# A change to a kernel

A Trainium2 kernel in raw Bass. Each change is traced through the code before it is run; then its result is given, and at the end why.

## The inputs

From the reference program:

~~~python
D_MODEL = 1024
BATCH = 1
SEQ = 256
DEPTH = 2
N_A_LAYERS = DEPTH // 2
N_B_LAYERS = DEPTH - N_A_LAYERS
GLA_HEADS = 4
GLA_KEY_DIM = D_MODEL // 2
GLA_VAL_DIM = D_MODEL
GLA_HK = GLA_KEY_DIM // GLA_HEADS
GLA_HV = GLA_VAL_DIM // GLA_HEADS
GLA_GATE_RANK = 16
GLA_GATE_NORM = 16.0
GLA_CHUNK = 64
A_PROJ = 2 * GLA_KEY_DIM + 2 * GLA_VAL_DIM + GLA_GATE_RANK
SWA_HEAD_DIM = 64
SWA_Q_HEADS = D_MODEL // SWA_HEAD_DIM
SWA_GROUP = 8
SWA_KV_HEADS = SWA_Q_HEADS // SWA_GROUP
WINDOW = 128
BLOCK = 128
KV_PROJ = 2 * SWA_KV_HEADS * SWA_HEAD_DIM
REL_BUCKETS = 32
REL_MAX_DIST = 128
D_FF = 4 * D_MODEL
EPS = 1e-6
NEG = -1e30
DEPTH_2 = 1
GRID_W = 64
HEAD_DIM_A = 128
N_Q_HEADS_A = 8
N_KV_HEADS_A = 2
ROPE_THETA = 10000.0
Q_BLOCK = 128
HEAD_DIM_B = 64
N_HEADS_PER_DIL = 4
DIL_PAIRS = ((128, 1), (512, 4), (2048, 16))
N_HEADS_B = N_HEADS_PER_DIL * len(DIL_PAIRS)
BAND_BLOCK = 64
N_REL_BUCKETS = 32
REL_MAX_DIST_2 = 1024
D_FF_2 = 4 * D_MODEL
D_PLE = 256
NORM_EPS = 1e-6
def setup_inputs(seed=0):
    out = dict(first_inputs(seed))
    for name, value in second_inputs(seed + 1).items():
        if name != "x":
            out[name + "_2"] = value
    return out
def setup_inputs(seed=0):
    import zlib
    import numpy as np
    out = dict(_drawn_inputs(seed))
    spreads = {}
    factors = {'a_onorm': 5.153,
     'kv_norm': 8.0,
     'b_sinks': 6.324,
     'ln_mlp': 3.58,
     'ln_final': 2.669,
     'norm_mix_g_2': 4.493,
     'b_gate_2': 8.0,
     'q_norm_g_2': 8.0,
     'k_norm_g_2': 8.0,
     'norm_ple_g_2': 62.84,
     'norm_mlp_g_2': 3.688}
    for name, (base, spread) in spreads.items():
        noise = np.random.default_rng([zlib.crc32(name.encode()), seed]).standard_normal(out[name].shape)
        drawn = base * np.exp(spread * noise) if base else spread * noise
        out[name] = __import__('jax').numpy.asarray(drawn.astype(out[name].dtype))
    for name, factor in factors.items():
        out[name] = (out[name] * factor).astype(out[name].dtype)
    return out
~~~

## The kernel

This version passes the check below. Parts that the changes do not touch are left out, as marked.

~~~python
from contextlib import ExitStack
import concourse.bass as bass
from concourse import mybir
import numpy as np
ALU = mybir.AluOpType
ACT = mybir.ActivationFunctionType
F32 = mybir.dt.float32
F32R = mybir.dt.float32r
I32 = mybir.dt.int32
AX = mybir.AxisListType.X
T, D, FF = 256, 1024, 4096
EPS = 1e-6
# ... lines 13 to 15 left out
    def then_inc(self, *a):
        return self
# ... lines 18 to 29 left out
        self.n, self.used, self.held, self.met, self.before = {}, {}, {}, {}, {}
# ... lines 31 to 34 left out
    def up(self, name, key=0, step=1):
        self.n[name] = self.n.get(name, 0) + step
        self.value[name, key] = (name, self.n[name])
        return self.sem(name), step
    def up_dma(self, name, key=0):
        return self.up("d_" + name, key, 16)
    def at(self, name, key=0):
        if not self.counted:
            return self.value.get((name, key), (name, 0))
        return self.value[name, key]
    def dma(self, name, key=0):
        return self.at("d_" + name, key)
    def due(self, who, *events):
        for name, v in events:
            if v and self.met.get((who, name), 0) < v:
                self.met[who, name] = v
                yield self.sem(name), v
# ... lines 52 to 72 left out
    def emptied(self, tile):
        return self.sem("ps%d_read" % (self.tile[tile][0] if tile in self.tile else 0)), 1
# ... lines 75 to 77 left out
    def empty(self, tile):
        b, n, _ = self.tile.get(tile, (0, 0, 0))
        return "ps%d_read" % b, n
# ... lines 81 to 94 left out
class Views:
    def __init__(self, S, A):
# ... lines 97 to 112 left out
        self.qt, self.kt, self.kd = M[:, 4096:5120], M[:, 5120:6144], M[:, 6144:7168]
# ... lines 114 to 182 left out
def tensor_program(pe, K, V):
# ... lines 184 to 197 left out
    def due(*events):
        return K.due("pe", *events)
# ... lines 200 to 240 left out
    def block(src, kt, n):
        j = turn["block"]
        turn["block"] += 1
        if not K.counted:
            K.blocks.append((src, kt, n))
        hi = V.hi[:, j % NS, 0:kt * n].rearrange("p (k n) -> p k n", k=kt)
        lo = V.lo[:, j % NS, 0:kt * n].rearrange("p (k n) -> p k n", k=kt)
        return j, hi, lo
    def gemm_a(name, w, c0, n, xT, ready, hook=None, after=None):
        kt = xT[0].shape[1]
        for f in range(0, n, 256):
            m = min(256, n - f)
            j, hi, lo = block(w[:, c0 + f:c0 + f + m], kt, m)
# ... lines 254 to 266 left out
            else:
                for i in range(0, m, 128):
                    mi = min(128, m - i)
                    t = weights_stand(b[0:mi, 2 * i:2 * i + 256], j, hi, lo, slice(i, i + mi), xT, range(kt), ready,
# ... lines 271 to 310 left out
    def gemm_b(name, w, c0, n, xT, ready, pairs=None, short=()):
        xT = xT if isinstance(xT[0], list) else [k_tiles(part) for part in xT]
        kt = len(xT[0])
        for f in range(0, n, 512):
            m = min(512, n - f)
            per = min(kt, SLOT // m)
            bs = acc_pair() if pairs is None else [2 * pairs, 2 * pairs + 1]
            bank = {}
            for k0 in range(0, kt, per):
                j, hi, lo = block(w[k0 * 128:(k0 + per) * 128, c0 + f:c0 + f + m], per, m)
                for c in range(2):
# ... lines 322 to 325 left out
                    t = weights_move(bank[c][:, 0:mc], j, hi, lo, slice(0, mc), xT, slice(c * 128, c * 128 + 128),
                                     range(k0, k0 + per), k0, ready, k0 == 0, k0 + per == kt)
                    if k0 + per == kt:
# ... lines 329 to 331 left out
                if k0 + per == kt:
# ... lines 333 to 337 left out
        K.value[name, key] = K.at("w_used", turn["block"] - 1)
# ... lines 339 to 414 left out
    def mlp(l, up, down, s, after):
# ... lines 416 to 419 left out
        def down_chunk(c4):
            up_parts = [k_tiles(part) for part in uT[c4 % 2]]
            for kk in range(2):
                k0 = c4 * 4 + kk * 2
                j, hi, lo = block(down[k0 * 128:k0 * 128 + 256, :], 2, D)
                for n in range(2):
                    for c in range(2):
                        if k0 == 0:
                            dn[n, c] = take(("dn", l, n, c), 2 * c + n)
                        t = weights_move(dn[n, c], j, hi, lo, slice(n * 512, n * 512 + 512), up_parts,
                                         slice(c * 128, c * 128 + 128), range(kk * 2, kk * 2 + 2), kk * 2,
# ... lines 431 to 433 left out
        def last_chunk(c4):
            blocks, up_parts = [], [k_tiles(part) for part in uT[c4 % 2]]
            for kk in range(2):
                k0 = c4 * 4 + kk * 2
                blocks.append(block(down[k0 * 128:k0 * 128 + 256, :], 2, D))
            for n, c in ((0, 0), (0, 1), (1, 0), (1, 1)):
# ... lines 440 to 442 left out
                for kk, (j, hi, lo) in enumerate(blocks):
                    t = weights_move(dn[n, c], j, hi, lo, nl, up_parts, sl, range(kk * 2, kk * 2 + 2), kk * 2,
                                     lambda k: K.at("u_lo", (l, 2 * c4 + 1)), False, kk == 1)
                    if (n, c) == (1, 1) and kk == 0:
# ... lines 447 to 472 left out
    kt_, qt, VV, AT = V.kt, V.qt, V.V, V.AT
# ... lines 474 to 518 left out
    def attn_gla():
        for h2 in range(2):
            tile = ("at", h2)
            b = take(tile, misc())
            for w in due(K.at("kt"), K.at("qt")):
# ... lines 524 to 534 left out
        for h in range(4):
            t = mm(b[:, h * 128:h * 128 + 128], V.kx[:, h, :, :].rearrange("p c t -> p (c t)"),
                   V.qx[:, h, :, :].rearrange("p c t -> p (c t)"), True, True)
        t.then_inc(*K.filled(("ax",)))
        b = take(("ac",), misc())
        for h2 in range(2):
            for c2 in range(2):
                for j in range(2):
                    a = (2 * h2 + j) * 256 + c2 * 128
                    n = (2 * h2 + c2) * 64
                    t = mm(b[64 * j:64 * j + 64, n:n + 64], V.kd[:, a:a + 64], qt[:, a + 64:a + 128], True, True)
        t.then_inc(*K.filled(("ac",)))
        yield
        for c2, h2 in ((0, 0), (1, 0), (0, 1), (1, 1)):
            tile = ("o", c2, h2)
            b = take(tile, misc())
            for w in due(K.empty(("at", 1)), K.empty(("ax",)), K.empty(("ac",)),
                         *[K.empty(("v", 512 * h2, c)) for c in range(2)]):
                pe.wait_ge(*w)
            for j in range(2):
                h = 2 * h2 + j
                out, cols = b[:, j * 256:j * 256 + 256], slice(h * 256, h * 256 + 256)
                t = mm(out, AT[:, h * 256 + c2 * 128:h * 256 + c2 * 128 + 128], VV[:, c2, cols], True, c2 == 0)
                if c2:
                    t = mm(out, V.AX[:, h * 128:h * 128 + 128], VV[:, 0, cols], False, True)
            t.then_inc(*K.filled(tile))
            if c2:
                yield
    attn = attn_gla()
    def k_and_v():
        yield from g
        yield from gemm_b(("v",), W, 1024, 1024, hT, h_ready(0))
    def gates_and_scores():
        yield from gates()
        yield
        for _ in range(3):
            next(attn)
            yield
    run_all((k_and_v(), 1), (gates_and_scores(), 1))
    gg = gemm_b(("gt",), W, 2048, 1024, hT, h_ready(0))
    for _ in range(6):
        next(gg)
        next(attn, None)
    next(gg)
    turn_parts("to", V.O, 0, K.at("gated", 0))
    run_all((gg, 1))
    last_use("hT_free", 1)
    project("pa", A["a_w_out"][0], 1, "to", lambda: turn_parts("to", V.O, 1, K.at("gated", 1)))
    mlp(0, A["w_up"][0], A["w_down"][0], 1, 2)
    last_use("mlp_end", 0)
    kvT, oT = yT, yT
    jq, hq, lq = block(A["b_w_q"][0][:, 0:256], 8, 256)
    jk, hk, lk = block(A["w_kv"], 8, 256)
    cols = [slice(0, 128), slice(128, 256)]
    q_bank = take(("q2",), 6)
    k_bank = take(("kk",), 7)
    def q_part(i, ks):
        return weights_stand(q_bank[:, 256 * i:256 * i + 256], jq, hq, lq, cols[i], hT, ks, h_ready(2),
                             i == 0 and ks[0] == 0, ks[-1] == 7)
    def kv_part(i, ks):
        return weights_stand((v_bank if i else k_bank)[:, 0:256], jk, hk, lk, cols[i], kvT, ks,
                             lambda k: K.empty(("nt", 2, k // 2)), ks[0] == 0, ks[-1] == 7)
    q_part(0, range(4))
    norm_rest(2)
    q_part(1, range(4))
    kv_part(0, range(4))
    v_bank = take(("vt",), 3)
    kv_part(1, range(4))
    q_part(0, range(4, 8))
    t = q_part(1, range(4, 8))
    t.then_inc(*K.filled(("q2",)))
    K.value["w_used", jq] = K.full(("q2",))
    rows_scale(2)
    kv_part(0, range(4, 8)).then_inc(*K.filled(("kk",)))
    kv_part(1, range(4, 8)).then_inc(*K.filled(("vt",)))
    K.value["w_used", jk] = K.full(("vt",))
    def q_ready(p):
        return K.empty(("q2",) if p < 2 else ("q", p))
    def scores(p):
        tile = ("sc", p)
# ... lines 615 to 621 stand in the diff
            mm(w_[:, j, 0:128], V.QT[r0:r0 + 64, p, 0:128], V.KT[r0:r0 + 64, kv, 0:128], True, True)
            t = mm(w_[:, j, 128:384], V.QT[r0:r0 + 64, p, 128:256], V.KT[r0:r0 + 64, kv, :], True, True)
        t.then_inc(*K.filled(tile))
    def turned(p):
        tile = ("pt", p)
        s = V.sw_s(p)
        take(tile, 6, 7)
        b = K.pair(tile, 384)
        for h in (1, 0):
            for w in due(K.at("sw_p", (p, h))):
                pe.wait_ge(*w)
            for n in range(3):
                t = tr(b[:, h, n * 128:n * 128 + 128], s[:, h, n * 128:n * 128 + 128])
        t.then_inc(*K.filled(tile))
    def values(p):
        tile = ("pv", p)
        v = V.sw_v(p)
        kv = p // 4
        w_ = take(tile, 2 + p % 2)[:, 0:256]
        for w in due(K.empty(("pt", p)), K.empty(("kv",))):
            pe.wait_ge(*w)
        v0, v1 = V.VW[:, 0, 64 * kv:64 * kv + 64], V.VW[:, 1, 64 * kv:64 * kv + 64]
        rows = [slice(0, 64), slice(64, 128)]
        for h in range(2):
            mm(w_[rows[h], 0:128], v0, v[:, h, 0:128], True, True)
        for h in range(2):
            mm(w_[rows[h], 128:256], v0, v[:, h, 128:256], True, False)
        for h in range(2):
            t = mm(w_[rows[h], 128:256], v1, v[:, h, 256:384], False, True)
        t.then_inc(*K.filled(tile))
    def v_turned():
        b = take(("kv",), 2)
        for w in due(K.empty(("vt",))):
            pe.wait_ge(*w)
        for c in range(2):
            t = tr(b[:, c * 128:c * 128 + 128], V.VT[:, c * 128:c * 128 + 128])
        t.then_inc(*K.filled(("kv",)))
    def window():
        scores(0)
        yield
        scores(1)
        v_turned()
        for i in range(1, 10):
            yield
            if i < 7:
                scores(i + 1)
            if i < 9:
                turned(i - 1)
            if i > 1:
                values(i - 2)
    def q_products():
        for f in (256, 512, 768):
            j, hi, lo = block(A["b_w_q"][0][:, f:f + 256], 8, 256)
            for i in range(2):
                tile = ("q", f // 128 + i)
                b = take(tile, 4 + i)
                t = weights_stand(b[:, 0:256], j, hi, lo, cols[i], hT, range(8), h_ready(2), True, True)
                t.then_inc(*K.filled(tile))
                yield
            K.value["w_used", j] = K.full(tile)
    def projection():
        w, o_parts = A["b_w_out"][0], [k_tiles(part) for part in oT]
        for k0, n in ((0, 0), (0, 1), (4, 0), (4, 1)):
            j, hi, lo = block(w[k0 * 128:k0 * 128 + 512, 512 * n:512 * n + 512], 4, 512)
            for c in range(2):
                tile = ("pr", n, c)
                if k0 == 0:
                    take(tile, 4 * (1 - n) + c)
                if (k0, n, c) == (4, 1, 1):
                    norm_early(3)
                t = weights_move(K.bank(tile), j, hi, lo, slice(0, 512), o_parts, slice(c * 128, c * 128 + 128),
                                 range(k0, k0 + 4), k0, lambda k: K.empty(("pv", k)), k0 == 0, k0 == 4)
                if k0:
                    t.then_inc(*K.filled(tile))
                elif c:
                    t.then_inc(*K.up("w_used", j))
                yield
            if k0:
                K.value["w_used", j] = K.full(("pr", n, 1))
    mix = window()
# ... lines 702 to 781 left out
    def fu_turned(h):
# ... lines 783 to 787 left out
        for kt in range(2):
            for c in range(2):
                t = tr(b[:, kt * 256 + c * 128:kt * 256 + c * 128 + 128],
                       s[:, c * 256 + kt * 128:c * 256 + kt * 128 + 128])
        t.then_inc(*K.filled(tile))
    def fu_values(h):
# ... lines 794 to 798 left out
        for kt in range(2):
            t = mm(b[:, 0:256], V.QA[:, kt, 1280 + (h // 4) * 128:1408 + (h // 4) * 128],
                   p[:, kt * 256:kt * 256 + 256], kt == 0, kt == 1)
# ... lines 802 to 913 left out
def vector_program(dve, K, V):
# ... lines 915 to 919 left out
    def due(*events):
        return K.due("dve", *events)
# ... lines 922 to 933 left out
    def lows_to(n):
        while block["lo"] < min(n, len(K.blocks)):
            j = block["lo"]
            block["lo"] += 1
            _, kt, m = K.blocks[j]
            r, h, l = V.raw[:, j % 3, 0:kt * m], V.hi[:, j % NS, 0:kt * m], V.lo[:, j % NS, 0:kt * m]
            half = kt * m // 2
# ... lines 941 to 959 left out
    def gemm_b(n, kt, evac):
        for f in range(0, n, 512):
            m = min(512, n - f)
            per = min(kt, SLOT // m)
            for k0 in range(0, kt, per):
                take()
                for c in range(2):
                    if k0 + per == kt:
# ... lines 968 to 1060 left out
    def mlp(l, s, after):
        state = {"n": 0, "late": []}
        def fill(n):
            tile = ("up", l, n // 2 * 2, n % 2 * 256)
# ... lines 1065 to 1084 left out
        def down_chunk():
            for kk in range(2):
# ... lines 1087 to 1122 left out
    bc, e1, qt, kt_, kd, O, AT = V.bc, V.e1, V.qt, V.kt, V.kd, V.O, V.AT
# ... lines 1124 to 1165 left out
    def gates():
# ... lines 1167 to 1212 left out
        tt(kt_, kt_, V.kT, ALU.mult).then_inc(*K.up("kt"))
# ... lines 1214 to 1229 left out
    def attn_gla():
        for h2 in range(2):
            tile = ("at", h2)
            for w in due(K.full(tile), K.at("at_zero"), K.dma("msk")):
                dve.wait_ge(*w)
            for n in range(4):
                t = dve.copy_predicated(AT[:, h2 * 512 + n * 128:h2 * 512 + n * 128 + 128], S["mask"][:, :],
                                        K.bank(tile)[:, n * 128:n * 128 + 128])
            t.then_inc(*K.emptied(tile))
        yield
        yield
        yield
        for c2, h2 in ((0, 0), (1, 0), (0, 1), (1, 1)):
            for w in due(K.empty(("o", c2, h2))):
                dve.wait_ge(*w)
            for j in range(2):
                h = 2 * h2 + j
                n = h * 2 + c2
                s = O[:, c2, h * 256:h * 256 + 256]
                for w in due(*([ev["sq"]] if "sq" in ev else [])):
                    dve.wait_ge(*w)
                ev["sq"] = step(dve.tensor_tensor_reduce(S["sq"][:, 0:256], s, s, 1.0, 0.0, ALU.mult, ALU.add,
                                                         st[:, 8 + n:9 + n]))
                K.value["o_ssq", 0] = ev["sq"]
            if c2:
                yield
        yield
        for w in due(K.at("o_rstd"), K.dma("bc", 3)):
            dve.wait_ge(*w)
        for h in range(4):
            for c in range(2):
                s = O[:, c, h * 256:h * 256 + 256]
                t = stt(s, s, st[:, 24 + h * 2 + c:25 + h * 2 + c], S["onorm"], ALU.mult, ALU.mult)
        ev["on"] = step(t)
        yield
    attn = attn_gla()
    def k_and_v():
        yield from g
        yield from gemm_b(1024, 8, lambda f, m, c: None)
    def gates_and_scores():
        yield from gates()
        yield
        for _ in range(3):
            next(attn)
            yield
    def gated(half):
        f = 512 * half
        for w in due(ev["on"], K.empty(("gt", f, 0)), K.empty(("gt", f, 1))):
            dve.wait_ge(*w)
        for c in range(2):
            s = O[:, c, f:f + 512]
            t = tt(s, s, V.GT[:, c, f:f + 512], ALU.mult)
        t.then_inc(*K.up("gated", half))
    run_all((k_and_v(), 1), (gates_and_scores(), 1))
    gg = gemm_b(1024, 8, ev_gate)
    for _ in range(6):
        next(gg)
        next(attn, None)
    gated(0)
    early()
    turn_parts("to", 0, None)
    next(gg)
    run_all((gg, 1))
    gated(1)
    project("pa", 1, lambda: turn_parts("to", 1, None))
    mlp(0, 1, 2)
    m_free = K.empty(("dn", 0, 1, 1))
    oT = yT
    kv_lows(0, 1)
    take()
    norm_rest(2)
    squares(2, *xs_free(2), *all_x(K, 2))
    kv_lows(2, 3)
    diagonals(2)
    for w in due(K.full(("rbt", 2))):
        dve.wait_ge(*w)
    dve.tensor_copy(RB[:, 0:256], K.bank(("rbt", 2))[:, 0:256]).then_inc(*K.emptied(("rbt", 2)))
    for w in due(K.full(("kk",)), m_free, *rb(2)):
        dve.wait_ge(*w)
    for g in range(2):
# ... lines 1310 to 1316 stand in the diff
    def soft(p):
        pp = K.pair(("sc", p), 384)
        s, c = V.sw_s(p), cc(p)
        for w in due(K.full(("sc", p)), K.dma("bias1", 7), *rb(2), *([K.full(("pt", p - 3))] if p >= 3 else [])):
            dve.wait_ge(*w)
        stt(s[:, :, 0:128], pp[:, :, 0:128], st[:, 6:7], V.BS[:, 2 * p:2 * p + 2, 128:256], ALU.mult, ALU.add)
        stt(s[:, :, 128:384], pp[:, :, 128:384], st[:, 7:8], V.BS[:, 2 * p:2 * p + 2, :], ALU.mult,
            ALU.add).then_inc(*K.emptied(("sc", p)))
        for w in due(K.empty(("sc", p))):
            dve.wait_ge(*w)
        dve.tensor_reduce(c[:, 0:2], s[:, :, 0:128], AX, ALU.max, negate=True)
        d = step(dve.tensor_reduce(c[:, 2:4], s[:, :, 128:384], AX, ALU.max, negate=True))
        nskb = S["nsink"][:, 2 * p:2 * p + 2].rearrange("p (a h) -> p a h", a=1).broadcast_to([128, 2, 2])
        for w in due(d, K.at("nsink")):
            dve.wait_ge(*w)
        tt(c[:, 4:8].rearrange("p (b h) -> p b h", b=2), c[:, 0:4].rearrange("p (b h) -> p b h", b=2), nskb,
           ALU.min).then_inc(*K.up("sw_max", p))
    def shares(p):
        s, c = V.sw_s(p), cc(p)
        for w in due(K.at("sw_exp", p)):
            dve.wait_ge(*w)
        d = step(tt(c[:, 20:24], c[:, 12:16], c[:, 16:20], ALU.add))
        for w in due(d):
            dve.wait_ge(*w)
        d = step(dve.reciprocal(c[:, 24:28], c[:, 20:24]))
        for w in due(d):
            dve.wait_ge(*w)
        for h in (1, 0):
            ts(s[:, h, 0:128], s[:, h, 0:128], c[:, 24 + h:25 + h], None, ALU.mult, None)
            ts(s[:, h, 128:384], s[:, h, 128:384], c[:, 26 + h:27 + h], None, ALU.mult, None).then_inc(
                *K.up("sw_p", (p, h)))
    def lows(p):
        for w in due(K.at("pv_hi", p)):
            dve.wait_ge(*w)
        tt(oT[1][:, p, :], K.bank(("pv", p))[:, 0:256], oT[0][:, p, :].bitcast(F32), ALU.subtract).then_inc(
# ... lines 1352 to 1362 stand in the diff
        for _ in range(n):
            yield
            take()
            yield
    mix = window()
    for _ in halves(3):
        next(mix)
    at = 0
    for _ in halves(4):
        next(mix, None)
        at += 1
        if at == 8:
            norm_early(3)
        if at > 4:
            n, c = (at - 5) // 2, (at - 5) % 2
            add_x(("pr", n, c), n, c)
        if at == 6:
            early()
    mlp(1, 3, 4)
    products_a = gemm_b(1536, 8, lambda f, m, c: None)
    next(products_a)
    norm_rest(4)
    next(products_a)
    early()
    squares("4a", *xs_free(4), *all_x(K, 4))
    for w in due(K.at("rstd", "4a"), K.dma("lnf"), K.full(("nt", 4, 3))):
        dve.wait_ge(*w)
    for c in range(2):
        for n in range(2):
            sl = slice(n * 512, n * 512 + 512)
            t = stt(x[:, c, sl], x[:, c, sl], st[:, 32 + c:33 + c], M[:, n * 512:n * 512 + 512], ALU.mult, ALU.mult)
    t.then_inc(*K.up("x_lnf"))
    squares("4b", K.at("x_lnf"))
    run_all((products_a, 1))
    diagonals(4)
    rows_scale(4)
    def ev_k(f):
        tile = ("kb", f)
        for w in due(K.full(tile), K.at("x_lnf"), *rb(4)):
            dve.wait_ge(*w)
        tt(M[:, 1536 + 2 * f:2048 + 2 * f], K.bank(tile), RB[:, :], ALU.mult).then_inc(*K.emptied(tile))
    def ev_q(f):
        tile = ("qb", f)
        for w in due(K.full(tile), K.at("x_lnf"), *rb(4)):
            dve.wait_ge(*w)
        stt(M[:, 2 * f:2 * f + 512], K.bank(tile), 0.125, RB[:, :], ALU.mult, ALU.mult).then_inc(*K.emptied(tile))
    def rope():
        s = st[:, 32:64]
        for c in range(2):
            X = V.QA[:, c, 0:1280]
            X3 = X.rearrange("p (h d) -> p h d", d=128)
            yield
            for w in due(K.at("ro_sq", c)):
                dve.wait_ge(*w)
            dve.tensor_reduce(s[:, 0:10], V.RT.rearrange("p (h d) -> p h d", d=128), AX, ALU.add).then_inc(
                *K.up("ro_ssq", c))
            yield
            x5 = X.rearrange("p (h a b d) -> p h a b d", a=2, b=2, d=32)
            r5 = V.RT.rearrange("p (h a b d) -> p h a b d", a=2, b=2, d=32)
            def turn(h, sin, cos):
                sn = sin[:, c, :].rearrange("p (a b d) -> p a b d", a=2, b=2)
                n = h.stop - h.start
                for bb in range(2):
                    for aa in range(2):
                        w_ = sn[:, aa:aa + 1, bb, :].broadcast_to([128, n, 32])
                        t = tt(r5[:, h, aa, bb, :], x5[:, h, aa, 1 - bb, :], w_, ALU.mult)
                d = step(t)
                for w in due(d):
                    dve.wait_ge(*w)
                return step(tt(X3[:, h, :], X3[:, h, :], cos[:, c:c + 1, :].broadcast_to([128, n, 128]), ALU.mult))
            for w in due(K.at("tables"), K.at("ro_ssq", c)):
                dve.wait_ge(*w)
            turn(slice(0, 8), S["sinq"], S["cosq"])
            yield
            for w in due(K.at("ro_rstd", c), K.dma("bc", 3), K.dma("rope", 3)):
                dve.wait_ge(*w)
            for h in (8, 9):
                t = stt(X3[:, h, :], X3[:, h, :], s[:, 20 + h:21 + h], S["kg"], ALU.mult, ALU.mult)
            d = step(t)
            for w in due(d):
# ... lines 1443 to 1663 left out
def scalar_program(act, K, V):
# ... lines 1665 to 1669 left out
    def due(*events):
        return K.due("act", *events)
# ... lines 1672 to 1679 left out
    def highs_to(n):
        while block["hi"] < min(n, len(K.blocks)):
            j = block["hi"]
            block["hi"] += 1
            _, kt, m = K.blocks[j]
            for w in due(K.dma("w%d" % (j % 3), j), *([K.at("w_used", j - NS)] if j >= NS else [])):
                act.wait_ge(*w)
            copy(V.hi[:, j % NS, 0:kt * m], V.raw[:, j % 3, 0:kt * m]).then_inc(*K.up("w_hi", j))
# ... lines 1688 to 1703 left out
    def gemm_b(n, kt, evac):
        for f in range(0, n, 512):
            m = min(512, n - f)
            per = min(kt, SLOT // m)
            for k0 in range(0, kt, per):
                take()
                for c in range(2):
                    if k0 + per == kt:
# ... lines 1712 to 1776 left out
            tile = ("up", l, n // 2 * 2, n % 2 * 256)
# ... lines 1778 to 1816 left out
    def gates():
# ... lines 1818 to 1831 left out
        actf(V.kt, bc, ACT.Exp, scale=-1.0).then_inc(*K.up("g_ek"))
# ... lines 1833 to 1930 left out
    def window():
        for i in range(11):
# ... lines 1933 to 1940 left out
            if i == 0:
                for w in due(K.full(("kv",)), K.at("rstd", 2)):
                    act.wait_ge(*w)
                for c in range(2):
                    t = copy(V.VW[:, c, :], K.bank(("kv",))[:, c * 128:c * 128 + 128], scale=st[:, 4 + c:5 + c])
                t.then_inc(*K.emptied(("kv",)))
# ... lines 1947 to 2156 left out
    def due(*events):
        return K.due("pool", *events)
# ... lines 2159 to 2274 left out
    for c, at in ((0, 54), (1, 44)):
# ... lines 2276 to 2278 left out
def sync_program(sp, K, V):
    A, S, M = V.A, V.S, V.M
    state = {"block": 0}
    def due(*events):
        return K.due("sp", *events)
# ... lines 2284 to 2287 left out
    def weights_to(n):
        while state["block"] < min(n, len(K.blocks)):
            j = state["block"]
            state["block"] += 1
            src, kt, m = K.blocks[j]
            for w in due(*([K.at("w_lo", j - 3)] if j >= 3 else [])):
                sp.wait_ge(*w)
            dst = V.raw[:, j % 3, 0:kt * m].rearrange("p (k n) -> p k n", k=kt)
# ... lines 2296 to 2393 left out
        K = Marks(nc, ctx, banks)
# ... lines 2395 to 2401 left out
        K.counted = True
# ... lines 2403 to 2465 left out
~~~

## The check

Each version is built for the chip and then run in the instruction-level simulator with its race detector on. The run must end, and the outputs must be finite and agree with the reference within bounds. A version can fail by a data race, a semaphore race, a deadlock, NaN or inf, wrong values, a read of memory that it has not written, or a refusal by the build. The simulator fills memory that was never written with NaN and refuses most reads of bytes that still belong to an earlier tile.

## Change 1, to the kernel above

~~~diff
--- before.py
+++ after.py
@@ -615,7 +615,7 @@
         take(tile, 0, 1)
         kv = p // 4
         w_ = K.pair(tile, 384)
-        for w in due(q_ready(p), K.empty(("kk",))):
+        for w in due(q_ready(p), K.empty(("kk",)) if kv else K.at("kt")):
             pe.wait_ge(*w)
         for j in range(2):
             r0 = 64 * j
@@ -1310,7 +1310,7 @@
         for half in range(2):
             t = tt(V.KT[64 * half:64 * half + 64, g, :], K.bank(("kk",))[64 * g:64 * g + 64, 0:256],
                    RB[64 * g:64 * g + 64, 0:256], ALU.mult)
-    t.then_inc(*K.emptied(("kk",)))
+        t.then_inc(*(K.emptied(("kk",)) if g else K.up("kt")))
     take()
     def cc(p):
         return S["cc"][:, 32 * (p % 3):32 * (p % 3) + 32]
@@ -1352,11 +1352,13 @@
             *K.emptied(("pv", p)))
     def window():
         for i in range(11):
+            if i == 1:
+                shares(0)
             if i < 8:
                 soft(i)
             if 3 <= i:
                 lows(i - 3)
-            if 0 < i < 9:
+            if 1 < i < 9:
                 shares(i - 1)
             yield
     def halves(n):
~~~

### Trace

1. The diff, hunk by hunk.
 - Tensor `scores(p)`: for `kv == 0` (p 0 to 3) the wait changes from `K.empty(("kk",))` to `K.at("kt")`; for `kv == 1` it stays. It guards reads of `V.KT`; the scores go to banks 0 and 1.
 - Vector K evacuation: the increment moves into the `g` loop. g = 0 does `K.up("kt")`, g = 1 does `K.emptied(("kk",))`.
 - Vector `window()`: `shares(0)` runs at i = 1 before `soft(1)`; the later guard becomes `1 < i < 9`.

2. Hunk 3, the count. Before, `shares(i - 1)` ran for i = 1..8, which is shares 0..7. Now i = 1 gives `shares(0)` and i = 2..8 gives 1..7, so each still runs once. `shares(0)` waits on `K.at("sw_exp", 0)`, which should follow `sw_max` 0 from `soft(0)` at i = 0.

3. Hunk 3, a cycle? ScalarE at i = 0 also waits for `K.full(("kv",))`, and PE issues `v_turned()` after `scores(1)`. `scores(1)` takes banks 0 and 1 again, which needs `K.emptied(("sc", 0))` from `soft(0)`, already issued on VectorE. It does not need `soft(1)`. Lines 1933 to 1940 of the scalar window are left out; on the printed lines no cycle appears.

4. Hunk 2, which writes does the early increment cover? With g = 0 the last `tt`, half 1, carries it, and half 0 precedes it on VectorE. The Trainium skill calls the VectorE queue strict FIFO, and the old code signalled four such writes with one increment. `scores(0)` to `scores(3)` read `V.KT[..., 0, :]` only, so the g = 0 part is the right data. PE writes banks 0 and 1 while VectorE still reads the `kk` bank 7, so these banks differ. `turned(0)` takes banks 6 and 7, and bank 7's release is the g = 1 `emptied`, still present. Placement is sound.

5. Is the name `kt` new? No. In vector `gates()`: `tt(kt_, kt_, V.kT, ALU.mult).then_inc(*K.up("kt"))`. This is the first layer's scaled key. Its reader is tensor `attn_gla()`: `for w in due(K.at("kt"), K.at("qt")):`.

6. What values result? `up(name, key=0)` does `self.n[name] += 1` and `self.value[name, key] = (name, self.n[name])`. Both calls use key 0. The gates call sets value `("kt", 0)` to `("kt", 1)`; the new call, much later in the same vector program, overwrites it with `("kt", 2)`. One entry therefore stands for two events, and the last one recorded wins.

7. Which value does PE see in the emitting pass? `at` returns `self.value[name, key]` once `K.counted` is true, without a default, whereas the earlier pass tolerates a missing entry. Entries therefore carry over from the counting pass to resolve forward references. At the start of the emitting pass the entry is `("kt", 2)`. If the tensor program is traced before the vector program, it reads 2. If the vector program is traced first, its second `up` has again left 2. The lines that drive the passes (2395 to 2401) are left out, but either order of whole programs gives 2.

8. Follow the wait. `K.due("pe", ("kt", 2))` finds `met` below 2 and yields a wait for `kt >= 2` in `attn_gla` at h2 = 0, the first layer. The gates increment brings the semaphore to 1. The second comes only after `for w in due(K.full(("kk",)), m_free, *rb(2))` on VectorE. `K.full(("kk",))` is raised by `kv_part(0, range(4, 8))`, which PE issues after `attn_gla`, the projection and `mlp(0, ...)`. PE is in order in its matmuls and wait stream, so it cannot reach that product past its own wait.

9. VectorE's side: in `attn_gla` it waits for `K.full(("at", 0))`, which PE raises only after the `kt` wait. VectorE therefore never arrives at the second `K.up("kt")`. PE waits on VectorE's later increment and VectorE waits on PE: a closed cycle on every schedule.

10. Remaining place: `scores(0)` would ask for `("kt", 2)` as well, the correct count for that site, but `met` would already hold 2. It is never reached.

11. Weighing: the window reordering and the split of the K evacuation close. The reused semaphore name raises the first-layer wait to a count that only a later stage supplies. No memory race or wrong value can precede it, since PE stops before any first-layer attention score. The forecast is a deadlock, certain on every schedule.

Verdict before the run: it deadlocks (chance of passing: 4 in 100).

### Result

The version deadlocked.

~~~text
DeadlockException: Deadlock detected!
simulate(): machine quiescent with 9 timeline(s) still parked — deadlock:
  Core 0: PE waits for DVE, DVE waits for PE.
  Core 0: PE is stuck at I-428 (EventSemaphore, just before kernel.py:206): kt (Sem128) is 1 and must be >= 2. DVE I-6360 (TensorTensor, kernel.py:923) would add 1, but comes 229 instructions after I-6002, where DVE is stuck.
  Core 0: DVE is stuck at I-6002 (EventSemaphore, just before kernel.py:1236): ps5_full (Sem102) is 4 and must be >= 5. PE I-432 (Matmult, kernel.py:206) would add 1, but comes 4 instructions after I-428, where PE is stuck; 18 more instructions would add to it.
  Core 0: ACT is stuck at I-7534 (Activation, kernel.py:1677): ps2_full (Sem111) is 1 and must be >= 2. PE I-451 (Matmult, kernel.py:206) would add 1, but comes 20 instructions after I-428, where PE is stuck; 30 more instructions would add to it.
  Core 0: PL is stuck at I-8633 (TensorScalarPtr, kernel.py:2164): v_step (Sem124) is 4 and must be >= 12. DVE I-9176 (ISA, kernel.py:1251) would add 1, but comes 14 instructions after I-6002, where DVE is stuck; 71 more instructions would add to it.
  Core 0: SP is stuck at I-8794 (DMACopy, kernel.py:2298): w_lo (Sem119) is 11 and must be >= 12. DVE I-6014 (TensorTensor, kernel.py:923) would add 1, but comes 10 instructions after I-6002, where DVE is stuck; 152 more
~~~

## Trying a fix

Steps 5 to 9 found this fault. PE at I-428 is the first-layer wait: kt (Sem128) is 1, must be >= 2. DVE I-6360 supplies the second increment, 229 instructions after I-6002, where DVE waits for ps5_full. The tail of the message is cut. A separate key keeps both recorded counts.

~~~diff
--- before.py
+++ after.py
@@ -616,5 +616,5 @@
         kv = p // 4
         w_ = K.pair(tile, 384)
-        for w in due(q_ready(p), K.empty(("kk",)) if kv else K.at("kt")):
+        for w in due(q_ready(p), K.empty(("kk",)) if kv else K.at("kt", 1)):
             pe.wait_ge(*w)
         for j in range(2):
@@ -1311,5 +1311,5 @@
             t = tt(V.KT[64 * half:64 * half + 64, g, :], K.bank(("kk",))[64 * g:64 * g + 64, 0:256],
                    RB[64 * g:64 * g + 64, 0:256], ALU.mult)
-        t.then_inc(*(K.emptied(("kk",)) if g else K.up("kt")))
+        t.then_inc(*(K.emptied(("kk",)) if g else K.up("kt", 1)))
     take()
     def cc(p):
~~~

Key 0 should keep count 1 for attn_gla, and key 1 count 2 for scores 0 to 3. Both increments come from VectorE in order, the second after the PE wait, so sharing the semaphore should not race. The early K signal and the split evacuation stay. The main risk is the moved shares(0): its wait for sw_exp now precedes soft(1), and part of the ScalarE window is left out. The printed order shows no cycle, so a pass is likely. Chance of passing: 87 in 100.

The patched version passed the check.

The pass confirms that a second key cures the deadlock: the first-layer wait keeps its own count, and `scores(0)` to `scores(3)` still wait for the early K signal. No order is added, and no part of the change is given up. The forecast's doubt about `shares(0)` rested on left-out scalar lines; the run shows no deadlock there. No run tested the window hunk alone, and the patched version was not run on a chip.

## Why change 1 failed

The deciding rule is in the kernel's `up` and `at`: they keep one count per name and key, and a reader gets the last one recorded before it is traced, the counting pass included. For the first-layer wait on PE that count was 2. Before the change the printed lines raised `kt` once, and the K release used its bank's own count.

A chip would be harmed too: the waits are emitted instructions that nothing can meet, and the Trainium skill's page "Debugging Trainium Hangs" lists unsatisfiable semaphore waits as a cause of hangs.

The trace in hindsight. The forecast was right. Steps 5 to 9 decided it, and the message confirms both the raised wait and the two parties. Step 7 rested partly on left-out lines, those that drive the two passes; the message settles that doubt. Step 3 left the scalar window's unseen lines open; the patched version keeps the reordered `shares(0)` and the split evacuation, and both pass the check there.

To carry over. When a change to a kernel with hand-kept semaphore counts adds an increment under an existing name and key, look up every other `up` and `at` of that pair: here the last count recorded replaced the one that the first-layer reader should wait for.
